# A change to a kernel

A Trainium2 kernel in Tile. Each change is traced through the code before it is run; then its result is given, and at the end why.

## The inputs

From the reference program:

~~~python
D_MODEL = 2048
BATCH = 1
SEQ = 256
DEPTH = 2
N_MEM = 256
EPS = 1e-6
SC_WIDTH = 1024
SC_KERNEL = 3
SSD_HEADS = 32
SSD_HEAD_DIM = 64
SSD_WIDTH = SSD_HEADS * SSD_HEAD_DIM
SSD_STATE = 128
SSD_GROUPS = 4
SSD_CONV = 4
SSD_CHUNK = 128
SSD_CONV_DIM = SSD_WIDTH + 2 * SSD_GROUPS * SSD_STATE
DT_MIN = 0.001
DT_MAX = 0.1
MLA_HEADS = 16
MLA_Q_RANK = 768
MLA_KV_RANK = 512
MLA_NOPE = 128
MLA_ROPE = 64
MLA_V = 128
MLA_WIDTH = MLA_HEADS * MLA_V
ROPE_THETA = 10000.0
Q_BLOCK = 128
MEM_HEADS = 4
MEM_HEAD_DIM = 128
MEM_WIDTH = MEM_HEADS * MEM_HEAD_DIM
EVEN_SPLITS = (SC_WIDTH, SC_WIDTH, SC_WIDTH, SC_WIDTH,
               SSD_WIDTH, SSD_CONV_DIM, SSD_HEADS, MEM_WIDTH, MEM_WIDTH)
EVEN_IN = sum(EVEN_SPLITS)
EVEN_OUT = SC_WIDTH + SSD_WIDTH + MEM_WIDTH
ODD_SPLITS = (MLA_Q_RANK, MLA_KV_RANK, MLA_ROPE, MLA_WIDTH, MEM_WIDTH, MEM_WIDTH)
ODD_IN = sum(ODD_SPLITS)
ODD_OUT = MLA_WIDTH + MEM_WIDTH
kernel_name = "hybrid_shortconv_ssd_mla_memory"
~~~

The reference program's inputs, by name, type and shape:

~~~text
x: float32 [1, 256, 2048]
mem: float32 [1, 256, 2048]
positions: int32 [1, 256]
mem_norm_w: float32 [2048]
norm0_w: float32 [2048]
w_in0: float32 [2048, 10272]
sc_conv_w: float32 [3, 1024]
ssd_conv_w: float32 [4, 3072]
ssd_conv_b: float32 [3072]
ssd_dt_bias: float32 [32]
ssd_a_log: float32 [32]
ssd_d: float32 [32]
ssd_norm_w: float32 [2048]
mem_k0: float32 [2048, 512]
mem_v0: float32 [2048, 512]
w_out0: float32 [3584, 2048]
norm1_w: float32 [2048]
w_in1: float32 [2048, 4416]
mla_q_norm_w: float32 [768]
mla_kv_norm_w: float32 [512]
mla_w_uq: float32 [768, 3072]
mla_w_ukv: float32 [512, 4096]
mem_k1: float32 [2048, 512]
mem_v1: float32 [2048, 512]
w_out1: float32 [2560, 2048]
final_norm_w: float32 [2048]
~~~

## The kernel

This version passes the check below. Parts that the changes do not touch are left out, as marked.

~~~python
from contextlib import ExitStack
import numpy as np
import concourse.bass as bass
import concourse.tile as tile
from concourse import mybir
from concourse.masks import make_identity
from concourse._compat import with_exitstack
F32 = mybir.dt.float32
F32R = mybir.dt.float32r
BF16 = mybir.dt.bfloat16
I32 = mybir.dt.int32
AF = mybir.ActivationFunctionType
ALU = mybir.AluOpType
AX = mybir.AxisListType
P = 128
T = 256
D = 2048
EPS = 1e-6
NEG = -1.0e30
MAGIC = 12582912.0
SPLIT_AHEAD = 2
RAMP = 1
LOAD_AHEAD = 2
SUB = 1024
RAW = 2048
N_SLOTS = 47
N_FIRST = 2
X_LOAD = 8
N_WARM = 17
O_LATE = 12
O_TURN = 8
CN_LAG = 2
CK_LAG = 3
PCB_LAG = 4
MQ_LAG = 2
MS_LAG = 3
MP_LAG = 2
KN_LAG = 2
SM_LAG = 3
PV_LAG = 3
DT_LAG = 3
XS_LAG = 4
XS_BUFS = 3
M_BUFS = 2
YP_LAG = 2
PG_LAG = 3
XD_BUFS = 2
HP_SPLIT = 1
HP_EV = 200
_COLS = {}
_NCOL = 0
for _n, _c in (("g0", 16), ("g1", 16), ("gq", 6), ("gkv", 4), ("ssd_g", 16), ("sc_w", 24),
               ("cv_w", 96), ("cv_b", 24), ("dt_b", 1), ("inv", 1), ("sgn", 1)):
    _COLS[_n] = _NCOL
    _NCOL += _c
_SSD_B = 16
_SSD_C = 20
def _inv_2pi_pieces():
    from fractions import Fraction
    pi = Fraction(31415926535897932384626433832795028841971693993751, 10 ** 49)
    c = 1 / (2 * pi)
    out = []
    e = 14
    for _ in range(5):
        q = int(c * 2 ** e)
        out.append(float(Fraction(q, 2 ** e)))
        c -= Fraction(q, 2 ** e)
        e += 12
    return out
class _Stream:
    def __init__(self, nc, pool, raw_bufs, w_bufs):
        self.nc, self.pool, self.raw_bufs, self.w_bufs = nc, pool, raw_bufs, w_bufs
        self.units, self.subs, self.raws = [], [], []
        self.n_load = self.n_split = 0
    def add(self, src, step, kts, mm, post, name, sub=SUB, pack=False):
        n = src.shape[1]
        assert n == step * kts
        ui = len(self.units)
        first = len(self.subs)
        off = 0
        while off < n:
            ln = min(RAW, n - off)
            ri = len(self.raws)
            self.raws.append(dict(src=src[:, off:off + ln], n=ln, name=f"{name}r{off}"))
            so = 0
            while so < ln:
                sl = min(sub, ln - so)
                self.subs.append(dict(raw=ri, off=so, n=sl, k0=(off + so) // step, step=step, pack=pack,
                                      name=f"{name}_{off + so}"))
                so += sl
            off += ln
        self.units.append(dict(first=first, last=len(self.subs), kts=kts, mm=mm, post=post, name=name))
    def _load(self, upto):
        while self.n_load < min(upto, len(self.raws)):
            r = self.raws[self.n_load]
            if self.n_load < N_FIRST:
                r["t"] = []
            else:
                t = self.pool.tile([P, RAW], F32, name=f"raw_{r['name']}", tag="raw", bufs=self.raw_bufs)
                r["t"] = [t[:, c:c + 512] for c in range(0, r["n"], 512)]
                r["all"] = t
            if self.n_load < 8:
                step = 512 if self.n_load < N_FIRST else 1024
                for c in range(0, r["n"], step):
                    at = self.n_load * RAW + c
                    if at % 1024 == 0:
                        self.hook(at // 1024)
                    if self.n_load < N_FIRST:
                        r["t"].append(self.slot(f"raw_{r['name']}_{c}"))
                        to = r["t"][-1]
                    else:
                        to = t[:, c:c + step]
                    self.tc.keep_in_program_order(
                        (self.nc.scalar if at == 0 else self.nc.sync).dma_start(to, r["src"][:, c:c + step]))
                    if at == 0:
                        self.first()
            else:
                self.nc.sync.dma_start(t[:, :r["n"]], r["src"])
            self.n_load += 1
    def _split(self, upto):
        while self.n_split < min(upto, len(self.subs)):
            s = self.subs[self.n_split]
            self._load(s["raw"] + 1)
            n = s["n"]
            raw = self.raws[s["raw"]]
            if "all" in raw:
                src = raw["all"][:, s["off"]:s["off"] + n]
            h = self.pool.tile([P, SUB], F32R, name=f"wh_{s['name']}", tag="wh", bufs=self.w_bufs)
            if s["pack"]:
                hv = h[:, :2 * n].rearrange("p (k e c) -> p k e c", e=2, c=s["step"])
                sv = src.rearrange("p (k c) -> p k c", c=s["step"])
                self.nc.scalar.copy(hv[:, :, 0], sv)
                self.nc.vector.tensor_tensor(hv[:, :, 1], sv, hv.bitcast(F32)[:, :, 0], ALU.subtract)
                s["h"], s["l"], s["w"] = h, h, 2 * s["step"]
                self.n_split += 1
                continue
            s["w"] = s["step"]
            l = self.pool.tile([P, SUB], F32R, name=f"wl_{s['name']}", tag="wl", bufs=self.w_bufs)
            if self.n_split < 16:
                self.between(self.n_split)
            step = n if "all" in raw else 512
            for c in range(0, n, step):
                e = slice(c, c + step)
                part = src[:, e] if "all" in raw else raw["t"][(s["off"] + c) // 512]
                with self.tc.high_priority(HP_SPLIT):
                    i1 = self.nc.scalar.copy(h[:, e], part)
                    i2 = self.nc.vector.tensor_tensor(l[:, e], part, h.bitcast(F32)[:, e], ALU.subtract)
                if self.n_split < 16:
                    self.tc.keep_in_program_order(i1)
                    self.tc.keep_in_program_order(i2)
            s["h"], s["l"] = h, l
            self.n_split += 1
    def prefetch(self):
        self._load(LOAD_AHEAD)
    def run(self):
        live = []
        for u in self.units:
            acc, lows = None, []
            for si in range(u["first"], u["last"]):
                s = self.subs[si]
                self._split(si + 1 + min(SPLIT_AHEAD, max(si - RAMP, 0)))
                self._load(s["raw"] + 1 + LOAD_AHEAD + max(N_FIRST - s["raw"], 0))
                st = s["w"]
                part = [(k, k == 0, k == u["kts"] - 1, s["h"][:, kk * st:(kk + 1) * st], s["l"][:, kk * st:(kk + 1) * st])
                        for kk, k in enumerate(range(s["k0"], s["k0"] + s["n"] // s["step"]))]
                if hasattr(u["mm"], "many"):
                    acc = u["mm"].high(acc, part)
                    lows += part
                    if (si - u["first"]) % 2 == 0 and si + 1 < u["last"]:
                        continue
                    if len(lows) > len(part):
                        live = [g for g in live if next(g, self) is not self]
                    u["mm"].low(acc, lows)
                    lows = []
                else:
                    for one in part:
                        acc = u["mm"](acc, *one)
                live = [g for g in live if next(g, self) is not self]
            g = u["post"](acc)
            if g is not None and next(g, self) is not self:
                live.append(g)
        while live:
            live = [g for g in live if next(g, self) is not self]
@with_exitstack
def trunk_kernel(ctx, tc, a, out):
    nc = tc.nc
    V, A, G, PE = nc.vector, nc.scalar, nc.gpsimd, nc.tensor
    cst = ctx.enter_context(tc.tile_pool(name="cst", bufs=1))
    slot = ctx.enter_context(tc.tile_pool(name="slot", bufs=N_SLOTS))
    wp = ctx.enter_context(tc.tile_pool(name="wp", bufs=1))
    tp = ctx.enter_context(tc.tile_pool(name="tp", bufs=2))
    pmm = ctx.enter_context(tc.tile_pool(name="pmm", bufs=3, space=bass.MemoryType.PSUM))
    pat = ctx.enter_context(tc.tile_pool(name="pat", bufs=3, space=bass.MemoryType.PSUM))
    pyy = ctx.enter_context(tc.tile_pool(name="pyy", bufs=2, space=bass.MemoryType.PSUM))
    def S(name, dt=F32):
        return slot.tile([P, 512], dt, name=name, tag="s")
    def tmp(name, tag, bufs=2, shape=(P, T), dt=F32):
        return tp.tile(list(shape), dt, name=name, tag=tag, bufs=bufs)
    stream = _Stream(nc, wp, 3, 4)
    stream.tc = tc
    stream.slot = S
    ups = []
    for i in range(3):
        u_ = cst.tile([P, T + 4], F32, name=f"up{i}")
        G.memset(u_[:, 0:3], 0.0)
        ups.append(u_)
    def next_up():
        ups.append(ups.pop(0))
        return ups[-1]
    warm = cst.tile([P, 1], F32, name="warm")
    V.memset(warm, 0.0)
    wz = cst.tile([P, P], BF16, name="wz")
    V.memset(wz, 0.0)
    wps = pat.tile([P, 2, P], F32, name="warm_ps", tag="at")
    for _ in range(N_WARM):
        PE.matmul(wps, wz, wz.unsqueeze(1).to_broadcast([P, 2, P]), start=True, stop=True)
    cols = cst.tile([P, _NCOL], F32, name="cols")
    stream.first = lambda: tc.keep_in_program_order(A.activation(warm, warm, AF.Tanh))
    def col(name, i=0, n=P):
        if name in ("cv_w", "cv_b"):
            i += _COLS[name] - _COLS["cv_w"]
            return half[:, i:i + 1]
        return cols[:n, _COLS[name] + i:_COLS[name] + i + 1]
    c0 = _COLS["cv_w"]
    half = cst.tile([P, 120], F32, name="half")
    ident = cst.tile([P, P], F32, name="ident")
    make_identity(nc, ident)
    ones = cst.tile([P, P], F32, name="ones")
    G.memset(ones, 1.0)
    dbc = cst.tile([P, 32], F32, name="dbc")
    mask_qk = cst.tile([P, T], F32, name="mask_qk")
    G.memset(mask_qk, 0.0)
    G.affine_select(out=mask_qk[:, P:T], in_=mask_qk[:, P:T], compare_op=ALU.is_ge, fill=-NEG, base=0,
                    pattern=[[-1, P]], channel_multiplier=1)
    sel = cst.tile([64, 32], F32, name="sel")
    for i in range(2):
        G.tensor_copy(sel[i * 32:(i + 1) * 32], ident[i * 32:(i + 1) * 32, i * 32:(i + 1) * 32])
    tri = cst.tile([P, P], F32, name="tri")
    G.affine_select(out=tri, in_=ones, compare_op=ALU.is_ge, fill=0.0, base=0, pattern=[[1, P]], channel_multiplier=-1)
    ea = cst.tile([P, 64], F32, name="ea")
    dram = ctx.enter_context(tc.tile_pool(name="dram", bufs=1, space=bass.MemoryType.DRAM))
    acd = dram.tile([32, T], F32, name="acd")
    x1d = [dram.tile([P, 4 * T], F32, name=f"x1d{g}") for g in range(4)]
    def rsqrt(ssq, n, out):
# ... lines 245 to 253 left out
        for i in range(3):
            V.tensor_tensor(f, y, y, ALU.mult)
            V.scalar_tensor_tensor(f, f, -0.5, v, ALU.mult, ALU.mult)
            nxt = out if i == 2 else tmp("ny", "ny", 3, (P, 4))[:, :m]
            V.scalar_tensor_tensor(nxt, f, 1.5, y, ALU.add, ALU.mult)
            y = nxt
    def rcol(accs, n, name):
        pc = pat.tile([P, 2], F32, name=f"{name}_pc", tag="at")
        for i in range(2):
            for k, acc in enumerate(accs):
                PE.matmul(pc[:, i:i + 1], acc[:, i * P:(i + 1) * P], ones[:, 0:1], start=k == 0, stop=k == len(accs) - 1)
        r = tmp(f"{name}_r", "rcol", 3, (P, 2))
        rsqrt(pc, n, r)
        return r
    def rbcast(r, name, tag="rb", bufs=2):
        pb = pat.tile([P, T], F32, name=f"{name}_pb", tag="at")
        for i in range(2):
            dg = tmp("dg", "dg", 2, (P, P))
            V.tensor_scalar(dg, ident, r[:, i:i + 1], None, ALU.mult)
            PE.matmul(pb[:, i * P:(i + 1) * P], ones, dg, start=True, stop=True)
        rb = tmp(name, tag, bufs)
        A.copy(rb, pb)
        return rb
    def rfull(accs, n, name, tag="rb", bufs=2, spread=True, by=None):
        ps = pat.tile([P, T], F32, name=f"{name}_ss", tag="at")
        for k, acc in enumerate(accs):
            PE.matmul(ps, ones, acc, start=k == 0, stop=k == len(accs) - 1)
        out = tmp(name, tag, bufs)
        vf = S(f"{name}_vf")
        v, f = vf[:, 0:T], vf[:, T:2 * T]
        yi = S(f"{name}_yi", I32)[:, 0:T]
        if by is None:
            V.tensor_scalar(v, ps, 1.0 / n, EPS, ALU.mult, ALU.add)
        else:
            V.scalar_tensor_tensor(v, ps, 1.0 / n, by[1], ALU.mult, ALU.mult)
            V.tensor_scalar(v, v, EPS, None, ALU.add)
        V.tensor_copy(f, v.bitcast(I32))
        V.tensor_scalar(f, f, -0.5, 1597463007.0, ALU.mult, ALU.add)
        V.tensor_copy(yi, f)
        y = yi.bitcast(F32)
        for i in range(3):
            if spread:
                yield
            V.tensor_tensor(f, y, y, ALU.mult)
            V.scalar_tensor_tensor(f, f, -0.5, v, ALU.mult, ALU.mult)
            V.scalar_tensor_tensor(out, f, 1.5, y, ALU.add, ALU.mult)
            y = out
        if by is not None:
            V.tensor_tensor(out, out, by[0], ALU.mult)
        return out
    def hl(dst, src):
        A.copy(dst[:, 0:T], src)
        V.tensor_tensor(dst[:, T:2 * T], src, dst.bitcast(F32)[:, 0:T], ALU.subtract)
    def mm3(ps, lhs, rhs, start, stop):
        PE.matmul(ps, lhs[0], rhs[0], start=start, stop=False)
        PE.matmul(ps, lhs[0], rhs[1], start=False, stop=False)
        PE.matmul(ps, lhs[1], rhs[0], start=False, stop=stop)
    def split(src, h, l):
        A.copy(h, src)
        V.tensor_tensor(l, src, h.bitcast(F32), ALU.subtract)
        return h, l
    class mm_st:
        def __init__(self, x):
            self.x = x
        many = True
        def high(self, ps, part):
            if ps is None:
                ps = pmm.tile([P, 512], F32, name="ps_mm", tag="mm")
            for k, first, last, wh, wl in part:
                PE.matmul(ps, wh, self.x[k], start=first, stop=False)
            return ps
        def low(self, ps, part):
            for k, first, last, wh, wl in part:
                PE.matmul(ps[:, 0:T], wl, self.x[k][:, 0:T], start=False, stop=last)
    def mm_tm(x):
        def f(ps, k, first, last, wh, wl):
            if ps is None:
                ps = [pmm.tile([P, 512], F32, name=f"ps_tm{i}", tag="mm") for i in range(2)]
            for i in range(2):
                h, l = x[k][:, i * P:(i + 1) * P], x[k][:, T + i * P:T + (i + 1) * P]
                PE.matmul(ps[i], h, wh, start=first, stop=False)
                PE.matmul(ps[i], h, wl, start=False, stop=False)
                PE.matmul(ps[i], l, wh, start=False, stop=last)
            return ps
        return f
    def ev(ps, dst, m=P, scale=None):
        s1 = tmp("s1", "s1", 3)
        with tc.high_priority(HP_EV):
            if scale is None:
                A.copy(s1[:m], ps[:m, T:2 * T])
                V.tensor_tensor(dst, ps[:m, 0:T], s1[:m], ALU.add)
            else:
                A.mul(s1[:m], ps[:m, T:2 * T], scale)
                V.scalar_tensor_tensor(dst, ps[:m, 0:T], scale, s1[:m], ALU.mult, ALU.add)
    def silu(zh, name, dst=None):
        th = tmp(f"{name}_th", "th", 2)
        A.activation(th, zh, AF.Tanh)
        zs = tmp(name, "zs", 2) if dst is None else dst
        V.scalar_tensor_tensor(zs, th, 1.0, zh, ALU.add, ALU.mult)
        return zs
    memx = []
    x0 = []
    def mem_tile(k):
        return memx[(k + 1) // 2][:, (k + 1) % 2 * T:((k + 1) % 2 + 1) * T] if k else memx[0][:, 0:T]
    def load_mem(k):
        if k == 0 or k % 2 == 1:
            memx.append(S(f"memx{len(memx)}"))
        if k == 0:
            dst, src = memx[0][:, 0:T + 16], a["mem0"]
        elif k < 3 or k == 15:
            dst, src = mem_tile(k), a["memT"][:, (k - 1) * T:k * T]
        elif k % 2 == 1:
            dst, src = memx[-1], a["memT"][:, (k - 1) * T:(k + 1) * T]
        else:
            return
        tc.keep_in_program_order(nc.sync.dma_start(dst, src))
    stream.hook = load_mem
    stream.between = lambda k: memHL[k]
    def load_x():
        tc.keep_in_program_order(A.dma_start(cols, a["cols"]))
        G.tensor_scalar(half, cols[:, c0:c0 + 120], 0.5, None, ALU.mult)
        tc.keep_in_program_order(A.dma_start(dbc, a["ssd_d"].partition_broadcast(P)))
        for c in range(2):
            tc.keep_in_program_order(A.dma_start(ea[:, c * 32:(c + 1) * 32], a["a_log"].partition_broadcast(P)))
        for i in range(8):
            x0.append(S(f"x0_{i}"))
            nc.sync.dma_start(x0[i], a["xT"][:, 2 * i * T:(2 * i + 2) * T])
    class _Lazy:
        def __init__(self, make):
            self.t, self.make = [], make
        def __getitem__(self, k):
            while len(self.t) <= k:
                self.t.append(self.make(len(self.t)))
            return self.t[k]
    st = {}
    def make_mem(k):
        src, g = mem_tile(k), memx[0][:, T + k:T + k + 1]
        t = S(f"memHL{k}", F32R)
        if k == 0:
            tc.keep_in_program_order(V.tensor_scalar(t[:, 0:T], src, g, None, ALU.mult))
        else:
            tc.keep_in_program_order(A.activation(t[:, 0:T], src, AF.Copy, scale=g))
        tc.keep_in_program_order(V.scalar_tensor_tensor(t[:, T:2 * T], src, g, t.bitcast(F32)[:, 0:T],
                                                        ALU.mult, ALU.subtract))
        if k == 2:
# ... lines 399 to 402 left out
            V.tensor_tensor(st["macc"][:, 0:T], st["macc"][:, 0:T], sq[:, 0:T], ALU.add)
        elif k > 2 and (k % 2 == 0 or k == 15):
            n = 2 * T if k % 2 == 0 else T
            sq = S("msq")
            A.square(sq[:, 0:n], memx[-1][:, 0:n] if k == 15 else memx[k // 2])
            V.tensor_tensor(st["macc"][:, 0:n], st["macc"][:, 0:n], sq[:, 0:n], ALU.add)
        return t
# ... lines 410 to 413 left out
    def x_square():
        tc.keep_in_program_order(A.activation(ea, ea, AF.Exp))
        acc = S("xacc")
        for i in range(8):
            if i == 0:
                A.square(acc, x0[i])
            else:
                sq = S("sq2")
                A.square(sq, x0[i])
                V.tensor_tensor(acc, acc, sq, ALU.add)
        st["xacc"] = acc
    def x_norm():
        acc = st["xacc"]
        st["r0"] = yield from rfull([acc[:, 0:T], acc[:, T:2 * T]], D, "r0b")
    def x_split():
        r0 = st["r0"]
        for k in range(16):
            hn = tmp("hn", "hn", 2)
            V.scalar_tensor_tensor(hn, x0[k // 2][:, (k % 2) * T:(k % 2 + 1) * T], col("g0", k), r0, ALU.mult, ALU.mult)
            hh = S(f"h{k}", F32R)
            hl(hh, hn)
            hHL.append(hh)
            if k % 4 == 3:
                yield
    def rope_tables():
        rs_ = [S(f"rp{i}") for i in range(3)]
        R_ = lambda i: rs_[i // 2][:, (i % 2) * T:(i % 2 + 1) * T]
# ... lines 441 to 466 left out
        yield
        V.tensor_scalar(f, f, 0.4999999, -0.4999999, ALU.min, ALU.max)
        for _ in range(4):
            yield
        sn = cst.tile([P, T], F32, name="sinT")
        cs_ = cst.tile([P, T], F32, name="cosT")
# ... lines 473 to 480 left out
    def mem_norm():
        acc = st["macc"]
        rc = rcol([acc[:, 0:T], acc[:, T:2 * T]], D, "rmc")
        st["rmc"] = rc
        yield
        st["rm"] = rbcast(rc, "rm", "rm", 1)
    def put_k(l, j, ps):
        k = kT[l, j // 2][:, (j % 2) * T:(j % 2 + 1) * T]
        ev(ps, k)
        return k
# ... lines 491 to 506 left out
    def post_k1(j):
        def f(ps):
            k = put_k(1, j, ps)
            V.tensor_tensor(k, k, st["rm"], ALU.mult)
        return f
    def post_v1(ps):
        for i in range(2):
            with tc.high_priority(HP_EV):
                A.mul(vm[1][i], ps[i], st["rmc"][:, i:i + 1])
    def mm_kv0(pss, k, first, last, wh, wl):
        if pss is None:
            pss = ([(pyy if i < 2 else pat).tile([P, 512], F32, name=f"ps_k0{i}", tag="py" if i < 2 else "at")
                    for i in range(4)], None)
        for i in range(4):
            PE.matmul(pss[0][i], wh[:, i * P:(i + 1) * P], memHL[k], start=first, stop=False)
        for i in range(4):
            PE.matmul(pss[0][i][:, 0:T], wl[:, i * P:(i + 1) * P], memHL[k][:, 0:T], start=False, stop=last)
        if k == X_LOAD:
            load_x()
        return pss[0], mm_tm(memHL)(pss[1], k, first, last, wh[:, 512:], wl[:, 512:])
    stream.add(a["wkv0"], 1024, 16, mm_kv0, post_kv0, "wkv0")
    for j in range(4):
        stream.add(a["wk1"][j], P, 16, mm_st(memHL), post_k1(j), f"wk1_{j}")
    stream.add(a["wv1"][0], 512, 16, mm_tm(memHL), post_v1, "wv1")
    yHL = {}
    def mm_pk(x, m):
        def f(ps, k, first, last, w, _):
            if ps is None:
                ps = pmm.tile([P, 512], F32, name="ps_pk", tag="mm")
            PE.matmul(ps[:2 * m], w, x[k], start=first, stop=last)
            return ps
        return f
    def post_dt(ps):
# ... lines 540 to 543 left out
        pv = pat.tile([P, 64], F32, name="pt_dt", tag="at")
        for c in range(2):
            PE.matmul(pv[:, c * 32:(c + 1) * 32], v[:, c * P:(c + 1) * P], sel, start=True, stop=True)
        W_ = lambda n: tmp(n, n, 1, (P, 64))
        v = W_("dt_v")
        A.copy(v, pv)
        na = W_("dt_n")
        V.scalar_tensor_tensor(na, v, -1.0, v, ALU.mult, ALU.min)
        u = W_("dt_u")
        A.activation(u, na, AF.Exp)
# ... lines 554 to 564 left out
        dtt = cst.tile([P, 128], F32, name="dtt")
# ... lines 566 to 568 left out
        for _ in range(DT_LAG):
            yield
        pa = pat.tile([P, 96], F32, name="pa_dt", tag="at")
        PE.matmul(pa[:, 0:64], tri, dA, start=True, stop=True)
        PE.matmul(pa[:, 64:96], ones, dA[:, 0:32], start=True, stop=True)
        ac = cst.tile([P, 64], F32, name="acum")
        A.copy(ac, pa[:, 0:64])
# ... lines 576 to 582 left out
        pt = pat.tile([32, T], F32, name="pt_ac", tag="at")
# ... lines 584 to 588 left out
    def load_bc(j):
        t = tmp("acb", "acb", 3, (P, 2, 2, P))
        nc.sync.dma_start(t.rearrange("p h c q -> p (h c q)"),
                          acd[2 * j:2 * j + 2, :].rearrange("h t -> (h t)").unsqueeze(0).partition_broadcast(P))
        st["bc", j] = t
    def conv(up, j, taps, wname, dst, bias=None):
        if bias is None:
            V.tensor_scalar(dst, up[:, taps - 1:taps - 1 + T], col(wname, j * taps + taps - 1), None, ALU.mult)
        else:
            V.tensor_scalar(dst, up[:, taps - 1:taps - 1 + T], col(wname, j * taps + taps - 1), bias, ALU.mult, ALU.add)
        for t in range(taps - 2, -1, -1):
            V.scalar_tensor_tensor(dst, up[:, t:t + T], col(wname, j * taps + t), dst, ALU.mult, ALU.add)
    def conv_silu(ps, j, dst):
        up = next_up()
        ev(ps, up[:, 3:3 + T])
        c = tmp("cv", "ta", 2)
        conv(up, j, 4, "cv_w", c, col("cv_b", j))
        th = tmp("cth", "th", 2)
        A.activation(th, c, AF.Tanh)
        V.scalar_tensor_tensor(dst, th, 1.0, c, ALU.add, ALU.mult)
    Bt, Ct, cbT = {}, {}, {}
    def post_B(g):
        def f(ps):
            if g % 2 == 0:
                Bt[g] = S(f"Bt{g}")
                Bt[g + 1] = Bt[g][:, T:2 * T]
                Bt[g] = Bt[g][:, 0:T]
            conv_silu(ps, _SSD_B + g, Bt[g])
        return f
    def post_C(g):
        def f(ps):
            if g % 2 == 0:
                Ct[g] = S(f"Ct{g}")
                Ct[g + 1] = Ct[g][:, T:2 * T]
                Ct[g] = Ct[g][:, 0:T]
            cbT[g] = S(f"cbT{g}")[:, 0:384]
            if g >= 2:
                load_bc(g - 2)
            conv_silu(ps, _SSD_C + g, Ct[g])
            for _ in range(PCB_LAG):
                yield
            pc = pat.tile([P, 3, P], F32, name="pcb", tag="at")
            PE.matmul(pc[:, 0:2].rearrange("p c q -> p (c q)"), Bt[g][:, 0:P], Ct[g], start=True, stop=True)
            PE.matmul(pc[:, 2], Bt[g][:, P:T], Ct[g][:, P:T], start=True, stop=True)
            cb = cbT[g].rearrange("p (c q) -> p c q", c=3)
            A.copy(cb[:, 1], pc[:, 1])
            for c in (0, 2):
                V.tensor_tensor(cb[:, c], pc[:, c], tri, ALU.mult)
        return f
    def post_xs(j):
        def f(ps):
            g, jj = j // 4, j % 4
            if jj == 0:
                st["py"] = [pyy.tile([P, 512], F32, name=f"py{g}_{c}", tag="py") for c in range(2)]
                st["xsd"] = [S(f"xsd{g}_{c}") for c in range(2)]
                st["xe"] = S(f"xe{g}")
            py, xsd, xe = st["py"], st["xsd"], st["xe"]
            xs = tmp("xs", "xs", XS_BUFS)
            conv_silu(ps, j, xs)
            dtt = st["dtt"]
            bcq = st["bc", j]
            for hh in range(2):
                h = 2 * j + hh
                for c in range(2):
                    A.activation(bcq[:, hh, c], bcq[:, hh, c], AF.Relu, bias=st["ac"][:, c * 32 + h:c * 32 + h + 1],
                                 scale=-1.0)
            m = tmp("m", "m", M_BUFS, (P, 2, T))
            A.activation(m.rearrange("p h t -> p (h t)"), bcq.rearrange("p h c q -> p (h c q)"), AF.Exp, scale=-1.0)
            m4 = m.rearrange("p h (c q) -> p h c q", c=2)
            cb = cbT[g].rearrange("p (c q) -> p c q", c=3)[:, 0:3:2, :]
            G.tensor_tensor(m4, m4, cb.unsqueeze(1).to_broadcast([P, 2, 2, P]), ALU.mult)
            if j + 2 < 16:
                load_bc(j + 2)
            for _ in range(XS_LAG):
                yield
            pt = pat.tile([P, 2, 2, 64], F32, name="ptx", tag="at")
            for c in range(2):
                PE.transpose(pt[:, c].rearrange("p h d -> p (h d)"), xs[:, c * P:(c + 1) * P], ident)
            xd = tmp("xd", "xd", XD_BUFS, (P, 2, 2, 64))
            bc = lambda ap: ap.unsqueeze(2).to_broadcast([P, 2, 64])
            for c in range(2):
                V.tensor_tensor(xd[:, c], pt[:, c], bc(dtt[:, c * 32 + 2 * j:c * 32 + 2 * j + 2]), ALU.mult)
                V.tensor_tensor(xsd[c][:, jj * P:(jj + 1) * P].rearrange("p (h d) -> p h d", h=2), pt[:, c],
                                bc(dbc[:, 2 * j:2 * j + 2]), ALU.mult)
            V.tensor_tensor(xe[:, jj * P:(jj + 1) * P].rearrange("p (h d) -> p h d", h=2), pt[:, 0],
                            bc(dtt[:, 64 + 2 * j:64 + 2 * j + 2]), ALU.mult)
            for _ in range(YP_LAG):
                yield
            for hh in range(2):
                o = slice(jj * P + hh * 64, jj * P + hh * 64 + 64)
                for c in range(2):
                    PE.matmul(py[c][:, o], m[:, hh, c * P:(c + 1) * P], xd[:, c, hh, :], start=True, stop=True)
            if jj == 3:
                yo = pat.tile([P, 8, 64], F32, name="pyo", tag="at")
                PE.matmul(yo.rearrange("p h d -> p (h d)"), cbT[g][:, P:2 * P], xe, start=True, stop=True)
                yo_ = S(f"yo{g}")
                V.tensor_tensor(yo_.rearrange("p (h d) -> p h d", h=8), yo,
                                dtt[:, 96 + 8 * g:104 + 8 * g].unsqueeze(2).to_broadcast([P, 8, 64]), ALU.mult)
                G.tensor_tensor(xsd[1], xsd[1], yo_, ALU.add)
        return f
    def post_z(g):
        def f(ps):
            py, xsd = st["py"], st["xsd"]
            zs = []
            for c in range(2):
                th = S("zth")
                A.activation(th, ps[c], AF.Tanh, scale=0.5)
                V.scalar_tensor_tensor(th, th, 1.0, ps[c], ALU.add, ALU.mult)
                zs.append(th)
            yield
            yield
            ssq_ = tmp("gss", "gss", 2, (P, 2))
            hp = tc.high_priority(HP_EV)
            hp.__enter__()
            for c in range(2):
                V.tensor_tensor(xsd[c], py[c], xsd[c], ALU.add)
                V.scalar_tensor_tensor(xsd[c], xsd[c], 0.5, zs[c], ALU.mult, ALU.mult)
                A.activation(zs[c], xsd[c], AF.Square, accum_out=ssq_[:, c:c + 1])
            rg = tmp("grg", "grg", 2, (P, 2))
            rsqrt(ssq_, 512, rg)
            for c in range(2):
                V.tensor_scalar(xsd[c], xsd[c], rg[:, c:c + 1], None, ALU.mult)
            hp.__exit__(None, None, None)
            for _ in range(PG_LAG):
                yield
            for i in range(2):
                pt = pat.tile([P, 2, T], F32, name="ptg", tag="at")
                for e in range(2):
                    for c in range(2):
                        PE.transpose(pt[:, e, c * P:(c + 1) * P], xsd[c][:, (2 * i + e) * P:(2 * i + e + 1) * P], ident)
                for e in range(2):
                    jj = 4 * g + 2 * i + e
                    t = S(f"yb{jj}", F32R)
                    yHL[jj] = t
                    A.activation(t[:, 0:T], pt[:, e], AF.Copy, scale=col("ssd_g", jj))
                    V.scalar_tensor_tensor(t[:, T:2 * T], pt[:, e], col("ssd_g", jj), t.bitcast(F32)[:, 0:T],
                                           ALU.mult, ALU.subtract)
        return f
    def attn_mem(l, j, q, key):
# ... lines 728 to 731 left out
        for _ in range(MQ_LAG):
            yield
        ps = pat.tile([P, 2, T], F32, name="ps_s", tag="at")
        for i in range(2):
            b = slice(i * P, (i + 1) * P)
            mm3(ps[:, i], (qh[0][:, b], qh[1][:, b]), kh, True, True)
        nm = tmp("nm", "nm", 2, (P, 2))
        hp = tc.high_priority(HP_EV)
        hp.__enter__()
        V.tensor_reduce(nm, ps, AX.X, ALU.max, negate=True)
        p = S("p").rearrange("p (i t) -> p i t", t=T)
        sm = tmp("sm", "sm", 2, (P, 2))
# ... lines 744 to 749 left out
        for _ in range(MS_LAG):
            yield
        pt = pat.tile([P, 2, T], F32, name="ps_pt", tag="at")
# ... lines 753 to 759 left out
        for _ in range(MP_LAG):
            yield
        po = pyy.tile([P, T], F32, name="po", tag="py")
        for b in range(2):
            c = slice(b * T, (b + 1) * T)
            mm3(po, vh[b], (ph[0][:, c], ph[1][:, c]), b == 0, b == 1)
        y = tmp("ym", "hn", 2)
        V.tensor_tensor(y, po, st["zm", key], ALU.mult)
        yHL[key] = S(f"y{key}", F32R)
        hl(yHL[key], y)
    MS = 128 ** -0.5
    def post_mq0(j):
        def f(ps):
            q = tmp("q", "q", 3)
            ev(ps, q, scale=MS)
            yield
            yield from attn_mem(0, j, q, 16 + j)
        return f
    def post_mz0(j):
        def f(ps):
            zh = tmp("zh", "zh", 2)
            ev(ps, zh, scale=0.5)
            st["zm", 16 + j] = silu(zh, "zs")
        return f
    def post_scv(j):
        def f(ps):
            v = tmp("scv", "xs", XS_BUFS)
            ev(ps, v)
            st["scv"] = v
            if j == 0:
                yield from rope_tables()
        return f
    def post_scc(ps):
        c = tmp("scc", "ta", 2)
        ev(ps, c)
        up = next_up()
        V.tensor_tensor(up[:, 3:3 + T], c, st["scv"], ALU.mult)
        st["up"] = up[:, 1:]
    def post_scb(j):
        def f(ps):
            b = tmp("scb", "ta", 2)
            ev(ps, b)
            cv = tmp("sccv", "yd", 2)
            conv(st["up"], j, 3, "sc_w", cv)
            V.tensor_tensor(cv, cv, b, ALU.mult)
            st["scy"] = cv
        return f
    def post_scz(j):
        def f(ps):
            zh = tmp("zh", "zh", 2)
            ev(ps, zh, scale=0.5)
            zs = silu(zh, "zs")
            t = tmp("sct", "hn", 2)
            V.tensor_tensor(t, st["scy"], zs, ALU.mult)
            yHL[20 + j] = S(f"ya{j}", F32R)
            hl(yHL[20 + j], t)
        return f
    w0 = a["w_in0"]
    stream.add(a["w_dt"], 32, 16, mm_pk(hHL, 32), post_dt, "dt", pack=True)
    xb0 = 32
    for g in range(4):
        stream.add(w0[xb0 + 16 + g], P, 16, mm_st(hHL), post_B(g), f"B{g}")
    for g in range(4):
        stream.add(w0[xb0 + 20 + g], P, 16, mm_st(hHL), post_C(g), f"C{g}")
    for j in range(16):
        stream.add(w0[xb0 + j], P, 16, mm_st(hHL), post_xs(j), f"xs{j}")
        if j % 4 == 3:
            stream.add(a["w_z"][j // 4], 512, 16, mm_tm(hHL), post_z(j // 4), f"z{j // 4}")
    for j in range(4):
        stream.add(w0[56 + j], P, 16, mm_st(hHL), post_mq0(j), f"mq0_{j}")
        stream.add(w0[60 + j], P, 16, mm_st(hHL), post_mz0(j), f"mz0_{j}")
    for j in range(8):
        stream.add(w0[16 + j], P, 16, mm_st(hHL), post_scv(j), f"scv{j}")
        stream.add(w0[8 + j], P, 16, mm_st(hHL), post_scc, f"scc{j}")
        stream.add(w0[j], P, 16, mm_st(hHL), post_scb(j), f"scb{j}")
        stream.add(w0[24 + j], P, 16, mm_st(hHL), post_scz(j), f"scz{j}")
    h1 = []
    def post_x1(j):
        def f(ps):
            if j % 4 == 0:
                st["xr"] = [S(f"xr{j}_{i}") for i in range(2)]
                for i in range(2):
                    nc.sync.dma_start(st["xr"][i], a["xT"][:, (j + 2 * i) * T:(j + 2 * i + 2) * T])
            x = st["xr"][(j % 4) // 2][:, (j % 2) * T:(j % 2 + 1) * T]
            with tc.high_priority(HP_EV):
                V.tensor_tensor(x, ps[:, 0:T], x, ALU.add)
                V.tensor_tensor(x, ps[:, T:2 * T], x, ALU.add)
            hh = S(f"h1_{j}", F32R)
            A.activation(hh[:, 0:T], x, AF.Copy, scale=col("g1", j))
            V.scalar_tensor_tensor(hh[:, T:2 * T], x, col("g1", j), hh.bitcast(F32)[:, 0:T], ALU.mult, ALU.subtract)
            h1.append(hh)
            if j % 2 == 1:
                A.dma_start(x1d[j // 4][:, (j % 4 - 1) * T:(j % 4 + 1) * T], st["xr"][(j % 4) // 2])
            if j == 0:
                st["xacc"] = tmp("x1acc", "gacc", 2)
                A.square(st["xacc"], x)
            else:
                sq = tmp("sq", "sq", 2)
                A.square(sq, x)
                G.tensor_tensor(st["xacc"], st["xacc"], sq, ALU.add)
            if j == 15:
                yield
                st["r1"] = yield from rfull([st["xacc"]], D, "r1", "rm", 1, False)
        return f
    class _Y:
        def __getitem__(self, k):
            return yHL[k]
    for j in range(16):
        stream.add(a["w_out0"][j], P, 28, mm_st(_Y()), post_x1(j), f"wo0_{j}")
    def evr(ps, dst, m=P, scale=None):
        t = tmp("evr", "ta", 2)
        ev(ps, t[:m], m, scale)
        G.tensor_tensor(dst, t[:m], st["r1"][:m], ALU.mult)
    cHL = {"q": [], "kv": []}
    def post_c(which, j, n, gname):
        def f(ps):
            if j % 2 == 0:
                st["cr", which, j // 2] = S(f"cr{which}{j}")
            c = st["cr", which, j // 2][:, (j % 2) * T:(j % 2 + 1) * T]
            ev(ps, c)
            if j == 0:
                st["cacc"] = tmp("cacc", "gacc", 2)
                A.square(st["cacc"], c)
            else:
                sq = tmp("sq", "sq", 2)
                A.square(sq, c)
                G.tensor_tensor(st["cacc"], st["cacc"], sq, ALU.add)
            if j == n - 1:
                acc = st["cacc"]
                for _ in range(CN_LAG if n == 6 else CK_LAG):
                    yield
                if which == "q":
                    st["r1sq"] = S("r1sq")[:, 0:T]
                    V.tensor_tensor(st["r1sq"], st["r1"], st["r1"], ALU.mult)
                r = yield from rfull([acc], n * P, "rc", by=(st["r1"], st["r1sq"]))
                for i in range(n):
                    t = tmp("ct", "hn", 2)
                    V.scalar_tensor_tensor(t, st["cr", which, i // 2][:, (i % 2) * T:(i % 2 + 1) * T], col(gname, i), r,
                                           ALU.mult, ALU.mult)
                    hh = S(f"c{which}HL{i}", F32R)
                    hl(hh, t)
                    cHL[which].append(hh)
        return f
    def rope(src, dst):
        t = tmp("rop", "yd", 2)
        for i in range(4):
            A.copy(t[i * 32:(i + 1) * 32], src[(i ^ 1) * 32:(i ^ 1) * 32 + 32])
        V.tensor_tensor(t, t, st["sin"], ALU.mult)
        u = tmp("rop2", "gacc", 2)
        G.tensor_tensor(u, src, st["cos"], ALU.mult)
        G.tensor_tensor(dst, t, u, ALU.add)
    def post_kr(ps):
# ... lines 912 to 922 left out
        krp = cst.tile([P, 2, P], F32, name="krpad")
# ... lines 924 to 926 left out
        st["krp"] = krp
    def post_mq1(j):
        def f(ps):
            q = tmp("q", "q", 3)
            evr(ps, q, scale=MS)
            yield
            yield from attn_mem(1, j, q, 100 + j)
        return f
    def post_mz1(j):
        def f(ps):
            zh = tmp("zh", "zh", 2)
            evr(ps, zh, scale=0.5)
            st["zm", 100 + j] = silu(zh, "zs")
        return f
    w1 = a["w_in1"]
    for j in range(6):
        stream.add(w1[j], P, 16, mm_st(h1), post_c("q", j, 6, "gq"), f"cq{j}")
    for j in range(4):
        stream.add(w1[6 + j], P, 16, mm_st(h1), post_c("kv", j, 4, "gkv"), f"ckv{j}")
    stream.add(a["w_kr"], 64, 16, mm_pk(h1, 64), post_kr, "kr", sub=512, pack=True)
    AS = 192 ** -0.5
    def post_uqn(h):
        def f(ps):
            if h % 2 == 0:
                st["qnp"] = S(f"qn{h}")
            q = st["qnp"][:, (h % 2) * T:(h % 2 + 1) * T]
            ev(ps, q, scale=-AS)
            st["qn", h] = q
            qs = tmp("qnHL", "xs", XS_BUFS, (P, T), F32R)
            st["qnHL", h] = split(q[:, P:T], qs[:, 0:P], qs[:, P:T])
        return f
    def post_uqr(i):
        def f(ps):
            q = tmp("uqr", "zh", 2)
            ev(ps, q, scale=-AS)
            qr = tmp("uqrr", "q", 3)
            rope(q, qr)
            st["qr", i] = qr
            qs = tmp("qrHL", "sq", 2, (P, 2, P), F32R)
            for e in range(2):
                r, o = slice(64 * e, 64 * e + 64), slice(64 - 64 * e, P - 64 * e)
                A.copy(qs[r, e], qr[r, P:T])
                V.tensor_tensor(qs[o, e], qr[r, P:T], qs.bitcast(F32)[r, e], ALU.subtract)
            st["qrHL", i] = qs
        return f
    def post_uk(h, then):
        def f(ps):
            if h % 2 == 0:
                st["knp"] = S(f"kn{h}")
            k = st["knp"][:, (h % 2) * T:(h % 2 + 1) * T]
            ev(ps, k)
            ks = tmp("knHL", "acb", 3, (P, 512), F32R)
            st["kn", h], st["knHL", h] = k, split(k, ks[:, 0:T], ks[:, T:2 * T])
            for _ in range(KN_LAG + (h == 0)):
                yield
            yield from then(h)
        return f
    def post_uv(g):
        def f(ps):
            v1 = S(f"v{g}")
            A.copy(v1, ps[1])
            st["v", g] = split(ps[0], S(f"v{g}_h", F32R), S(f"v{g}_l", F32R)) + (v1,)
        return f
    def mla(h):
        zs = st["zc", h]
        q, k, qr = st["qn", h], st["kn", h], st["qr", h // 2]
        qs, (krh, krl) = st["qrHL", h // 2][:, h % 2], st["krHL"]
        ps = pat.tile([P, 384], F32, name="ps_l", tag="at")
        PE.matmul(ps[:, 0:P], q[:, 0:P], k[:, 0:P], start=True, stop=False)
        PE.matmul(ps[:, 0:P], qr[:, 0:P], st["krp"][:, h % 2], start=False, stop=True)
        mm3(ps[:, P:384], st["qnHL", h], st["knHL", h], True, False)
        PE.matmul(ps[:, P:384], qs, krh, start=False, stop=False)
        PE.matmul(ps[:, P:384], qs, krl, start=False, stop=True)
        nm = tmp("nm", "nm", 2, (P, 2))
        p = S("pl")
        sm = tmp("sm", "sm", 2, (P, 2))
        hp = tc.high_priority(HP_EV)
        hp.__enter__()
        for i, (b, m) in enumerate(((slice(0, P), mask_qk[:, P:T]), (slice(P, 384), mask_qk))):
            V.tensor_tensor_reduce(p[:, b], ps[:, b], m, 1.0, -NEG, ALU.add, ALU.min, nm[:, i:i + 1])
            A.activation(p[:, b], p[:, b], AF.Exp, bias=nm[:, i:i + 1], scale=-1.0, accum_out=sm[:, i:i + 1])
        V.reciprocal(sm, sm)
        V.tensor_scalar(p[:, 0:P], p[:, 0:P], sm[:, 0:1], None, ALU.mult)
        V.tensor_scalar(p[:, P:384], p[:, P:384], sm[:, 1:2], None, ALU.mult)
        hp.__exit__(None, None, None)
        for _ in range(SM_LAG):
            yield
        pt = pat.tile([P, 384], F32, name="ps_lt", tag="at")
        for i in range(3):
            PE.transpose(pt[:, i * P:(i + 1) * P], p[:, i * P:(i + 1) * P], ident)
        pT = tmp("plT", "m", M_BUFS, (P, 512), F32R)
        p1 = tmp("plT1", "plT1", 2, (P, P))
        ph = split(pt[:, 0:T], pT[:, 0:T], pT[:, T:2 * T])
        A.copy(p1, pt[:, T:384])
        for _ in range(PV_LAG):
            yield
        po = pyy.tile([P, T], F32, name="pol", tag="py")
        vh, vl, v1 = st["v", h // 4]
        hs = slice((h % 4) * P, (h % 4 + 1) * P)
        mm3(po, (vh[:, hs], vl[:, hs]), ph, True, False)
        PE.matmul(po[:, P:T], v1[:, hs], p1, start=False, stop=True)
        y = tmp("yl", "hn", 2)
        V.tensor_tensor(y, po, zs, ALU.mult)
        yHL[200 + h] = S(f"yl{h}", F32R)
        hl(yHL[200 + h], y)
    def post_zc(h):
        def f(ps):
            zh = tmp("zh", "zh", 2)
            evr(ps, zh, scale=0.5)
            if h % 2 == 0:
                st["zcp"] = S(f"zc{h}")
            st["zc", h] = silu(zh, "zs", dst=st["zcp"][:, (h % 2) * T:(h % 2 + 1) * T])
        return f
    for h in range(16):
        stream.add(w1[10 + h], P, 16, mm_st(h1), post_zc(h), f"zc{h}")
        if h % 3 == 1 and h < 12:
            j = h // 3
            stream.add(w1[26 + j], P, 16, mm_st(h1), post_mq1(j), f"mq1_{j}")
            stream.add(w1[30 + j], P, 16, mm_st(h1), post_mz1(j), f"mz1_{j}")
    for i in range(8):
        if i % 2 == 0:
            stream.add(a["w_uv"][i // 2], 512, 4, mm_tm(cHL["kv"]), post_uv(i // 2), f"uv{i}")
        stream.add(a["w_uqr"][i], P, 6, mm_st(cHL["q"]), post_uqr(i), f"uqr{i}")
        for h in (2 * i, 2 * i + 1):
            stream.add(a["w_uqn"][h], P, 6, mm_st(cHL["q"]), post_uqn(h), f"uqn{h}")
            stream.add(a["w_uk"][h], P, 4, mm_st(cHL["kv"]), post_uk(h, mla), f"uk{h}")
    x1t = [[None] * 4 for _ in range(2)]
    ssq = cst.tile([P, 2, 5], F32, name="ssq")
    class _Y1:
        def __getitem__(self, k):
            return yHL[100 + k] if k < 4 else yHL[200 + k - 4]
    def prep_o(g):
        gfin = [S(f"gf{g}_{i}") for i in range(2)]
        for i in range(2):
            nc.sync.dma_start(gfin[i], a["gf"][:, g * 512:(g + 1) * 512].partition_broadcast(P))
        xg = [S(f"xg{g}_{i}") for i in range(2)]
        for i in range(2):
            nc.sync.dma_start(xg[i], x1d[g][:, 2 * i * T:(2 * i + 2) * T])
        st["o", g] = (gfin, xg)
    def turn_o(g):
        gfin, xg = st["o", g]
        xts = []
        for i in range(2):
            pt = pat.tile([P, 512], F32, name="pt_x", tag="at")
            for c in range(4):
                PE.transpose(pt[:, c * P:(c + 1) * P], xg[c // 2][:, (c % 2) * T + i * P:(c % 2) * T + (i + 1) * P], ident)
            xt = S(f"x1t{g}_{i}")
            A.copy(xt, pt)
            xts.append(xt)
        st["o", g] = (gfin, xts)
    def mm_o(g):
        y1 = _Y1()
        late = O_LATE if g == 3 else 20
        held = []
        def one(ps, i, k, first, last, wh, wl, parts=None):
            h, l = y1[k][:, i * P:(i + 1) * P], y1[k][:, T + i * P:T + (i + 1) * P]
            for c0, p in (parts or ps[i]):
                n = slice(c0, c0 + p.shape[1])
                PE.matmul(p, h, wh[:, n], start=first, stop=False)
                PE.matmul(p, h, wl[:, n], start=False, stop=False)
                PE.matmul(p, l, wh[:, n], start=False, stop=last)
        def f(ps, k, first, last, wh, wl):
            if ps is None:
                if g < 3:
                    ps = [[(0, pmm.tile([P, 512], F32, name=f"ps_o{i}", tag="mm"))] for i in range(2)]
                else:
                    ps = [[(0, pmm.tile([P, 512], F32, name="ps_o0", tag="mm"))],
                          [(0, pmm.tile([P, 256], F32, name="ps_o1", tag="mm")),
                           (256, pyy.tile([P, 256], F32, name="ps_o2", tag="py"))]]
            if k == 2:
                prep_o(g)
            if k == O_TURN:
                turn_o(g)
            one(ps, 0, k, first, last, wh, wl)
            if k < late:
                one(ps, 1, k, first, last, wh, wl)
            else:
                held.append((k, first, last, wh, wl))
                if last:
                    for part in ps[1]:
                        for e in held:
                            one(ps, 1, *e, parts=[part])
            return ps
        return f
    def post_o(g):
        def f(ps):
            gfin, xts = st["o", g]
            for i in range(2):
                xt = xts[i]
                if g == 3:
                    pre = tmp("rp", "rp", 2, (P, 1))
                    V.tensor_reduce(pre, ssq[:, i, 0:3], AX.X, ALU.add)
                    V.tensor_scalar(pre, pre, 1.0 / D, EPS, ALU.mult, ALU.add)
                for pi, (c0, p) in enumerate(ps[i]):
                    n = slice(c0, c0 + p.shape[1])
                    V.tensor_tensor(xt[:, n], p, xt[:, n], ALU.add)
                    jk = S("jk")
                    A.activation(jk[:, n], xt[:, n], AF.Square, accum_out=ssq[:, i, g + pi:g + pi + 1])
                    if pi + 1 < len(ps[i]):
                        V.scalar_tensor_tensor(pre, ssq[:, i, 3:4], 1.0 / D, pre, ALU.mult, ALU.add)
                    V.tensor_tensor(gfin[i][:, n], xt[:, n], gfin[i][:, n], ALU.mult)
                x1t[i][g] = gfin[i]
                if g == 2 and i == 1:
                    A.activation(warm, ssq[:, 1, 2:3], AF.Sqrt)
                if g == 3:
                    s_ = ssq[:, i, 2 + len(ps[i]):3 + len(ps[i])]
                    v, y, z = (tmp(n, n, 2, (P, 1)) for n in ("rv", "ry", "rz"))
                    A.activation(y, s_, AF.Sqrt, scale=1.0 / D, bias=pre)
                    V.scalar_tensor_tensor(v, s_, 1.0 / D, pre, ALU.mult, ALU.add)
                    V.reciprocal(y, y)
                    V.tensor_tensor(z, y, y, ALU.mult)
                    V.scalar_tensor_tensor(z, z, -0.5, v, ALU.mult, ALU.mult)
                    V.scalar_tensor_tensor(y, z, 1.5, y, ALU.add, ALU.mult)
                    for gg in (3, 0, 1, 2):
                        xo = x1t[i][gg]
                        if gg == 0:
                            A.mul(xo, xo, y)
                        else:
                            V.tensor_scalar(xo, xo, y, None, ALU.mult)
                        (A if gg == 0 else nc.sync).dma_start(out[i * P:(i + 1) * P, gg * 512:(gg + 1) * 512], xo)
        return f
    for g in range(4):
        stream.add(a["w_out1"][g], 512, 20, mm_o(g), post_o(g), f"wo1_{g}")
    stream.run()
def _pack_st(w):
    k, c = w.shape
    return np.ascontiguousarray(w.reshape(k // P, P, c // P, P).transpose(2, 1, 0, 3).reshape(c // P, P, k))
def _pack_tm(w):
    k, c = w.shape
    return np.ascontiguousarray(w.reshape(k // P, P, c // 512, 512).transpose(2, 1, 0, 3).reshape(c // 512, P, (k // P) * 512))
def _pack_x(x):
    t, d = x.shape
    return np.ascontiguousarray(x.T.reshape(d // P, P, t).transpose(1, 0, 2).reshape(P, (d // P) * t))
def _vec(v):
    return v.reshape(-1, P).T
def _inv_freq():
    return (10000.0 ** (-np.arange(32) / 32)).astype(np.float32)
def _layout(i):
    f = lambda n: np.asarray(i[n])
    w0 = f("w_in0")
    dt0 = 4 * 1024 + 2048 + 3072
    w1 = f("w_in1")
    o1 = 768 + 512
    uq = f("mla_w_uq").reshape(768, 16, 192)
# ... lines 1171 to 1173 left out
    def conv_cols(w):
        taps, c = w.shape
        return w.reshape(taps, c // P, P).transpose(2, 1, 0).reshape(P, (c // P) * taps)
    def pad(v):
        r = np.zeros((P, 1), np.float32)
        r[:v.shape[0], 0] = v
        return r
    cols = np.concatenate([
# ... lines 1182 to 1184 left out
        np.tile(_inv_freq(), 4)[:, None], np.tile(np.repeat(np.array([-1.0, 1.0], np.float32), 32), 2)[:, None]],
        axis=1)
    mem = _pack_x(f("mem")[0])
    return {
# ... lines 1189 to 1202 left out
        "w_out0": _pack_st(np.concatenate([wo0[1024:3072], wo0[3072:], wo0[:1024]], axis=0)),
        "w_in1": _pack_st(np.concatenate([w1[:, :o1], w1[:, o1 + 64:]], axis=1)),
        "w_kr": np.ascontiguousarray(w1[:, o1:o1 + 64].reshape(16, P, 64).transpose(1, 0, 2).reshape(P, 1024)),
        "w_uqn": _pack_st(uq[:, :, :128].reshape(768, 2048)),
        "w_uqr": _pack_st(uq[:, :, 128:].reshape(768, 1024)),
# ... lines 1208 to 1211 left out
def kernel(**inputs):
    import concourse.bacc as bacc
    from concourse.bass_utils import run_bass_kernel_spmd
    nc = bacc.Bacc("TRN2", target_bir_lowering=False, num_devices=1)
    arrays, args = {}, {}
    for name, v in _layout(inputs).items():
        arrays[f"in_{name}_dram"] = v
        args[name] = nc.dram_tensor(f"in_{name}_dram", v.shape, mybir.dt.from_np(v.dtype), kind="ExternalInput").ap()
    out = nc.dram_tensor("out_0_dram", (T, D), F32, kind="ExternalOutput").ap()
# ... lines 1221 to 1225 left out
~~~

## The check

Each version is built for the chip and then run in the instruction-level simulator with its race detector on. The run must end, and the outputs must be finite and agree with the reference within bounds. A version can fail by a data race, a semaphore race, a deadlock, NaN or inf, wrong values, a read of memory that it has not written, or a refusal by the build. The simulator fills memory that was never written with NaN and refuses most reads of bytes that still belong to an earlier tile. Tile gives a tile its slot at its first write; tiles of one tag take their slots in the order in which the code first writes them, while other ready work may be reordered; a deadlock over slots is found when the kernel is built.

## Change 1, to the kernel above

~~~diff
--- before.py
+++ after.py
@@ -36,8 +36,8 @@
 MS_LAG = 3
 MP_LAG = 2
 KN_LAG = 2
-SM_LAG = 3
-PV_LAG = 3
+SM_LAG = 2
+PV_LAG = 2
 DT_LAG = 3
 XS_LAG = 4
 XS_BUFS = 3
@@ -977,7 +977,7 @@
             ev(ps, k)
             ks = tmp("knHL", "acb", 3, (P, 512), F32R)
             st["kn", h], st["knHL", h] = k, split(k, ks[:, 0:T], ks[:, T:2 * T])
-            for _ in range(KN_LAG + (h == 0)):
+            for _ in range(KN_LAG):
                 yield
             yield from then(h)
         return f
@@ -988,7 +988,6 @@
             st["v", g] = split(ps[0], S(f"v{g}_h", F32R), S(f"v{g}_l", F32R)) + (v1,)
         return f
     def mla(h):
-        zs = st["zc", h]
         q, k, qr = st["qn", h], st["kn", h], st["qr", h // 2]
         qs, (krh, krl) = st["qrHL", h // 2][:, h % 2], st["krHL"]
         ps = pat.tile([P, 384], F32, name="ps_l", tag="at")
@@ -1026,7 +1025,7 @@
         mm3(po, (vh[:, hs], vl[:, hs]), ph, True, False)
         PE.matmul(po[:, P:T], v1[:, hs], p1, start=False, stop=True)
         y = tmp("yl", "hn", 2)
-        V.tensor_tensor(y, po, zs, ALU.mult)
+        V.tensor_tensor(y, po, st["zc", h], ALU.mult)
         yHL[200 + h] = S(f"yl{h}", F32R)
         hl(yHL[200 + h], y)
     def post_zc(h):
@@ -1037,12 +1036,16 @@
                 st["zcp"] = S(f"zc{h}")
             st["zc", h] = silu(zh, "zs", dst=st["zcp"][:, (h % 2) * T:(h % 2 + 1) * T])
         return f
-    for h in range(16):
+    def add_zc(h):
         stream.add(w1[10 + h], P, 16, mm_st(h1), post_zc(h), f"zc{h}")
-        if h % 3 == 1 and h < 12:
-            j = h // 3
-            stream.add(w1[26 + j], P, 16, mm_st(h1), post_mq1(j), f"mq1_{j}")
-            stream.add(w1[30 + j], P, 16, mm_st(h1), post_mz1(j), f"mz1_{j}")
+    def add_mem(j):
+        stream.add(w1[26 + j], P, 16, mm_st(h1), post_mq1(j), f"mq1_{j}")
+        stream.add(w1[30 + j], P, 16, mm_st(h1), post_mz1(j), f"mz1_{j}")
+    fill = [(add_zc, 0), (add_zc, 1), (add_mem, 0), (add_zc, 2)]
+    for j in range(16):
+        fill.append((add_mem, 1 + j // 4) if j in (2, 6, 10) else (add_zc, j + 3 - min((j + 1) // 4, 3)))
+    for f, i in fill[:4]:
+        f(i)
     for i in range(8):
         if i % 2 == 0:
             stream.add(a["w_uv"][i // 2], 512, 4, mm_tm(cHL["kv"]), post_uv(i // 2), f"uv{i}")
@@ -1050,6 +1053,8 @@
         for h in (2 * i, 2 * i + 1):
             stream.add(a["w_uqn"][h], P, 6, mm_st(cHL["q"]), post_uqn(h), f"uqn{h}")
             stream.add(a["w_uk"][h], P, 4, mm_st(cHL["kv"]), post_uk(h, mla), f"uk{h}")
+            f, n = fill[4 + h]
+            f(n)
     x1t = [[None] * 4 for _ in range(2)]
     ssq = cst.tile([P, 2, 5], F32, name="ssq")
     class _Y1:
~~~

### Trace

1. Hunks in order.
 - `SM_LAG`, `PV_LAG`: 3 to 2, so `mla` yields fewer times.
 - `post_uk`: head 0 loses its extra yield.
 - `mla`: the lookup `st["zc", h]` moves from entry to the final multiply.
 - `add_zc`, `add_mem`, `fill`: the 16 zc units and 4 memory pairs leave the block before MLA. Four entries run first; one runs after each `uk{h}`. This touches `h1`, the zc tiles and tag "s" (47 slots), PSUM tags "mm", "at", "py", and small tags "ta", "zh", "q", "zs".
 - No explicit semaphore, shape or DMA is edited.

2. Indices of `fill`. The prefix is zc0, zc1, mem0, zc2. Then j=0 gives 3, j=1 gives 4, j=2 is mem1, j=3 gives 6-1=5, j=4 and 5 give 6 and 7, j=6 is mem2, j=7 to 9 give 8 to 10, j=10 is mem3, j=11 gives 14-3=11, and j=12 to 15 give 12 to 15. All units appear once and in order, so an even zc always makes `st["zcp"]` before its odd partner. This closes.

3. Is `st["zc", h]` set before its lookup? A 2-sub `mm_st` unit advances `live` twice, a 1-sub unit once. `mla(h)` takes scores at advance 2 (2 KN yields), transposes at 4, and the final part at 6. The tightest heads are 11 to 15: zc11 follows uk11, gives advances 1 and 2, and `post_zc(11)` then runs at once, having no yield. Advance 6 falls in uqn12. Head 15 ends in the fourth sub of wo1_0 (k=6,7), while `yHL[215]` is needed at k=19. This closes.

4. Are the `cHL` lists filled before uv0? After ckv3 the generator needs three CK advances and three from `rfull`. The kr unit gives two, zc0 two, zc1 two, so it finishes there, before uv0. For head 0, uv0, uqr0 and uqn0 precede uk0, so every printed input exists without the extra yield. The rest of `post_kr` is left out.

5. Small tags. "q" holds mq1_1, qr0 and qr1 among three buffers; qr0's last reader is `mla(1)` at its advance 2, before mq1_1. The "zs" tile of mem j is read at that memory generator's eighth advance, long before two more are written. The PSUM "at" and "py" tiles of `mla` and `attn_mem` are filled and drained inside one segment. Nothing closes a cycle here.

6. Tag "s". Which tiles live longer now? `h1` is 16 slots: `hh = S(f"h1_{j}", F32R)`. Its last reader was a zc or memory unit before MLA; it is now zc15, after uk15. `cHL` adds 10 slots, last read by uqn15 and uk15. So 26 slots stand through most of MLA, beside `yl{h}` (one per head, read only by wo1) and `y100+`.

 Can zc15 be pulled ahead to free `h1`? "mm" has 3 buffers first written in code order. uqn14's, uk14's and uqn15's tiles can hold all three until `ev` writes `qn14` or `kn14`, so uk15's tile, and zc15's behind it, need one of these. Both are "s" tiles allocated after everything discussed below. So `h1` and `cHL` cannot be released earlier.

7. Layer-1 memory keys and values are also alive until mem3: `kT[1, 1]` (512 columns by `put_k`) and `vm[1][0]`, `vm[1][1]` (each takes a 512-wide `ps[i]`). Their allocation lines are left out, so can they lie outside the slot pool? Printed bytes per partition:
 - slots 47·2048 = 96256; raw 24576; wh and wl 32768.
 - tp: 28 one-KiB buffers (rb 2, s1 3, th 2, zs 2, hn 2, ta 2, zh 2, yd 2, xs 3, q 3, sq 2, gacc 2, rm 1) = 28672; m 4096; acb 6144; xd 2048; plT1 1024; dg 1024.
 - cst: ups 3120, wz 256, cols 820, half 480, ident, ones and tri 1536, dbc 128, mask 1024, sel 128, sin and cos 2048, dtt 512, acum 256, ea 256, krpad 1024 = 11588.
 
 The sum is 208196. The Trainium skill, on SBUF, gives about 208 KiB usable, so at most about 4,600 bytes remain, before the small tiles that this sum leaves out. The two layers' kT and vm, all produced before layer 0, come to eight 2048-byte fp32 tiles if the layers match; at most two fit outside the slots. At least most of them must be "s" tiles. The end of layer 0 fits this too: hHL 16, yHL 27, plus 4 layer-1 tiles makes 47.

8. Middle trip, heads 8 to 10, counting slots that cannot be freed. Code order: uk9; zc10 (`yl8`, then `pl9`, then tile zc10); uqr5; uqn10 (`qn10`); uk10 (`kn10`); mq1_3, whose first advance runs the end of `mla(9)` and writes `yl9`, and whose second writes `pl10`. Before `yl9`:
 - h1 16, cHL 10: 26
 - y100 to y102: 3, total 29
 - yl0 to yl8: 9, total 38
 - v2, v2_h, v2_l, needed by `mla(11)`: 41
 - zc10, needed by `mla(10)` and `mla(11)`: 42
 - qn10, kn10, read by the scores of `mla(11)`: 44
 - kT[1,1], vm[1][0], vm[1][1], needed by mem3: 47

 `pl9`, `zc8`, `qn8` and `kn8` are already counted as free, since their readers need no further slot.

9. Can any of the 47 be freed by reordering? The scores of `mla(11)` use an "at" tile first written after mem3's `ps_s` and `ps_pt`. `ps_pt` transposes `S("p")`, allocated after `yl9`; so `qn10` and `kn10` wait. v2 and zc10 wait on `mla(11)` as well. The memory tiles: mem3's unseen split lines might release `kT[1,1]` early. Then `yl9` fits, but `pl10` meets 26+3+10+3+1+2+2 = 47. With both vm tiles in slots it is blocked in turn, as its own release chain and `S("p")` come after it. With no spare slot from elsewhere this is not enough unless fewer than two memory tiles are in the pool. An "s" tile for the krHL pair (lines left out) would only make this worse.

10. Remaining places. With no memory tile in the pool the count would peak at 46 or 47 and fit: `S("p")` at 45 held, `yl10` at 46. At `kn14` only 42 are held, so the tail would be safe. uv3's three tiles also fit, because the final matmul and multiply of `mla(11)` free v2 and zc10 without a slot. Values, operands and engines are unchanged, and Tile draws the waits, so no race or wrong value was found.

11. Weighing. The lookup order and indices close; the fault is the extended life of the 16 `h1` tiles. Near `yl9` or `pl10`, all 47 slots belong to tiles whose last readers need later slots, a cycle found while the kernel is built. The doubt is only where the unseen `kT` and `vm` are allocated, and the space sum points to the slot pool. Forecast: deadlock over tag "s".

Verdict before the run: it deadlocks (chance of passing: 12 in 100).

### Result

The version deadlocked.

~~~text
DeadlockException: Deadlock detected!
Tile pl_10005 (needed by I-10007, InstCustomDveAnt from kernel.py::1005) is waiting for a slot of tag 's' of pool 'slot' (bufs=47); all of that tag's slots are held by ckvHL0_8072, ckvHL1_8077, ckvHL2_8082, ckvHL3_8087, cqHL0_7803, cqHL1_7808, cqHL2_7813, cqHL3_7818, cqHL4_7823, cqHL5_7828, h1_0_6040, h1_10_6902, h1_11_6987, h1_12_7077, h1_13_7162, h1_14_7248, h1_15_7333, h1_1_6124, h1_2_6210, h1_3_6295, h1_4_6385, h1_5_6470, h1_6_6556, h1_7_6641, h1_8_6731, h1_9_6816, kT1_1_135, kn8_9946, krHL_7947, qn8_9924, v2_9851, v2_h_9853, v2_l_9854, vm1_0_138, vm1_1_139, y100_8398, y101_9077, y102_9839 [cut]
Tile raw_uk12r0_10618 (needed by I-10619, InstDMACopy from kernel.py::118) is waiting for a slot of tag 'raw' of pool 'wp' (bufs=3); all of that tag's slots are held by raw_uqn12r0_10559, raw_uqr6r0_10475, raw_uv6r0_10444.
Tile ps_mm_10446 (needed by I-10447, InstMatmult from kernel.py::323) is waiting for a slot of tag 'mm' of pool 'pmm' (bufs=3); all of that tag's slots are held by ps_mm_10203, ps_mm_10238, ps_mm_10405.
Tile wh_uv6_1024_10486 (needed by I-10488, InstTensorCopy from kernel.py::146) is waiting for a slot of tag 'wh' of pool 'wp' (bufs=4); all of that tag's slots are held by wh_uk11_0_10346, wh_uv6_0_10471, wh_zc11_0_10401, wh_zc11_1024_10440.
If the tiles on a line above must be live at the same time, raise bufs= for their tag or give some of them another tag.
  line 1226, in kernel: with tile.TileContext(nc) as tc:
~~~

## Trying a fix

Steps 6 to 9 found this: h1 outlives its slots. The stuck tile pl_10005 is likely head 8's, earlier than forecast: krHL_7947 takes a slot, and kn8_9946 and qn8_9924 are held. The list is cut after y102_9839; its nine missing names are likely yl0 to yl7 and zc8.

~~~diff
--- before.py
+++ after.py
@@ -1025,8 +1025,9 @@
         mm3(po, (vh[:, hs], vl[:, hs]), ph, True, False)
         PE.matmul(po[:, P:T], v1[:, hs], p1, start=False, stop=True)
-        y = tmp("yl", "hn", 2)
+        if h % 2 == 0:
+            st["yp"] = S(f"yp{h}")
+        y = st["yp"][:, (h % 2) * T:(h % 2 + 1) * T]
         V.tensor_tensor(y, po, st["zc", h], ALU.mult)
-        yHL[200 + h] = S(f"yl{h}", F32R)
-        hl(yHL[200 + h], y)
+        st["y", h] = y
     def post_zc(h):
         def f(ps):
@@ -1060,5 +1061,11 @@
     class _Y1:
         def __getitem__(self, k):
-            return yHL[100 + k] if k < 4 else yHL[200 + k - 4]
+            if k < 4:
+                return yHL[100 + k]
+            h = k - 4
+            if 200 + h not in yHL:
+                yHL[200 + h] = S(f"yl{h}", F32R)
+                hl(yHL[200 + h], st["y", h])
+            return yHL[200 + h]
     def prep_o(g):
         gfin = [S(f"gf{g}_{i}") for i in range(2)]
~~~

Unsplit outputs take one slot per two heads; wo1_0 splits them after zc15 releases h1. At head 8's pl the count falls from 48 to 44; at head 15's it is at most 27+4+8+3+1+2+1=46. Head 15's output is written by k=7, before k=19. Space is unchanged. The risk is unseen "s" tiles around mem3, though its counts match or stay below mem2's, which were passed, or a fault after head 8 that the deadlock hid. Chance of passing: 84 in 100.

The patched version passed the check.

The run confirms that the two edits together remove the deadlock, and that no other fault shows in the check; neither edit was run alone, and nothing was run on a chip. The counts near mem3 and the nine unprinted holders remain guesses. The patch cures the fault and keeps `fill`; it gives up splitting outputs during MLA. Another place is `fill` itself, with more units before MLA.

## Why change 1 failed

The order is in the section on the check: tiles of one tag are first written in code order. A slot returns only after its tile's last use. If every holder's last use waits, directly or through other waits, for the waiting tile, the order is a cycle. Before the change, the zc and memory units stood ahead of MLA, so `h1` and the layer-1 memory tiles were released before the head outputs piled up.

On a chip. The build stops while the instructions are being ordered, so no program exists and nothing reaches a chip.

The trace in hindsight. The forecast was right. Step 6 decided it, with step 7's sum placing the memory tiles in the pool, a guess over left-out lines that the message settles: it lists three of them as holders.

False: step 11, "Near `yl9` or `pl10`, all 47 slots". The pool is full at `pl_10005`, likely head 8's, earlier than either. Step 8's list omits `krHL_7947`, so its state of 47 before `yl9` would be 48 and is never reached. Step 10's "`S("p")` at 45 held" likewise becomes 46, and its "`yl10` at 46" becomes 47. Step 9 left that pair open. Step 10's "At `kn14` only 42 are held" and "the tail would be safe" are false as well: `h1` and `cHL` 26, `y100` to `y103` 4, `yl0` to `yl12` 13, the three v3 tiles and `qn14` make 47, and `krHL` makes 48. So step 10's "and fit" and step 11's "The doubt is only where" fail too: the tail would block even with no memory tile in the pool. Step 6's 26 slots stand exactly in the message.

The patched version leaves the long life of `h1` as it is and halves what the head outputs hold beside it.

To carry over. When units are moved later in a stream, recount each slot tag at every allocation up to their new place, with all the tiles alive there, including those whose last reader did not move, such as `krHL`. If the moved tiles must stay, look for others that can wait in a smaller form.
